# A change to a kernel

A Trainium2 kernel in raw Bass. Each change is traced through the code before it is run; then its result is given, and at the end why.

## The inputs

From the reference program:

~~~python
D_MODEL = 1024
BATCH = 1
SEQ = 512
DEPTH = 1
DEC_BATCH = 1
DEC_SEQ = 32
PAST_LEN = 128
CHUNK = 64
QBLOCK = 128
EPS = 1e-6
NEG_INF = -1e30
A_HEADS = 8
A_HEAD_DIM = 64
A_WIDTH = A_HEADS * A_HEAD_DIM
DECAY_LORA = 64
AAA_LORA = 64
GATE_LORA = 160
A_COLS = 3 * A_WIDTH + DECAY_LORA + AAA_LORA + GATE_LORA
GN_EPS = 64e-5
SPLIT_A = (A_WIDTH, 2 * A_WIDTH, 3 * A_WIDTH, 3 * A_WIDTH + DECAY_LORA,
           3 * A_WIDTH + DECAY_LORA + AAA_LORA)
B_HEADS = 4
B_HEAD_DIM = 64
B_VDIM = 2 * B_HEAD_DIM
B_QK_WIDTH = B_HEADS * 2 * B_HEAD_DIM
B_V_WIDTH = B_HEADS * B_VDIM
B_COLS = 2 * B_QK_WIDTH + B_V_WIDTH
GATE_COLS = 2 * D_MODEL
N_IN = A_COLS + B_COLS + GATE_COLS
SPLIT_IN = (A_COLS, A_COLS + B_QK_WIDTH, A_COLS + 2 * B_QK_WIDTH, A_COLS + B_COLS)
D_FF = ((8 * D_MODEL + 3 * 256 - 1) // (3 * 256)) * 256
kernel_name = 'rwkv7_diffattn_gated_streaming_encoder'
~~~

The reference program's inputs, by name, type and shape:

~~~text
x_prompt: float32 [1, 512, 1024]
x_sample: float32 [1, 32, 1024]
cache_k: float32 [1, 1, 128, 4, 2, 64]
cache_v: float32 [1, 1, 128, 4, 128]
state_wkv: float32 [1, 1, 8, 64, 64]
state_shift: float32 [1, 1, 1, 1824]
norm_mix_pre: float32 [1, 1024]
norm_mix_post: float32 [1, 1024]
norm_ffn_pre: float32 [1, 1024]
norm_ffn_post: float32 [1, 1024]
w_in: float32 [1, 1024, 5408]
b_gate: float32 [1, 2048]
rwkv_mu: float32 [1, 1824]
rwkv_w0: float32 [1, 512]
rwkv_w2: float32 [1, 64, 512]
rwkv_a0: float32 [1, 512]
rwkv_a2: float32 [1, 64, 512]
rwkv_g2: float32 [1, 160, 512]
rwkv_k_k: float32 [1, 512]
rwkv_k_a: float32 [1, 512]
rwkv_r_k: float32 [1, 8, 64]
rwkv_ln_w: float32 [1, 512]
rwkv_ln_b: float32 [1, 512]
diff_lq1: float32 [1, 64]
diff_lk1: float32 [1, 64]
diff_lq2: float32 [1, 64]
diff_lk2: float32 [1, 64]
diff_subln: float32 [1, 128]
w_out_a: float32 [1, 512, 1024]
w_out_b: float32 [1, 512, 1024]
w_o: float32 [1, 1024, 1024]
w_ffn_in: float32 [1, 1024, 5632]
w_ffn_out: float32 [1, 2816, 1024]
~~~

## The kernel

This version passes the check below. Parts that the changes do not touch are left out, as marked.

~~~python
import math
from contextlib import ExitStack
import numpy as np
import concourse.bass as bass
from concourse import mybir
ALU = mybir.AluOpType
ACT = mybir.ActivationFunctionType
AX = mybir.AxisListType
F32 = mybir.dt.float32
F32R = mybir.dt.float32r
P = 128
D = 1024
KT = D // P
SEQ, DEC, PAST = 512, 32, 128
TOK = SEQ + DEC
HALF = TOK // 2
J = TOK + 1
JS = SEQ + 1
CHUNK = 64
NCH = SEQ // CHUNK
EPS = 1e-6
NEG = -1e30
AH, AD = 8, 64
AW = AH * AD
CT = AW // P
GATE_LORA = 160
A_COLS = 3 * AW + 64 + 64 + GATE_LORA
GN_EPS = 64e-5
BH, BD_, BV = 4, 64, 128
BW = BH * BV
N_IN = A_COLS + 3 * BW + 2 * D
D_FF = ((8 * D + 3 * 256 - 1) // (3 * 256)) * 256
FT = D_FF // P
LAM_INIT = 0.8 - 0.6 * math.exp(0.0)
SCALE = BD_ ** -0.5
DECAY = math.exp(-0.5)
LEVELS = [2, 4, 8, 16]
B32 = 32
TILES = [(t * P, P) for t in range(SEQ // P)] + [(SEQ, DEC)]
NT = len(TILES)
SAMPLE = NT - 1
NC = 15
CCOL = [min(P * i, A_COLS - P) for i in range(NC)]
CR, CK, CV, CWA, CG, CG2 = 0, 4, 8, 12, 13, 14
G2P = P - 32
PV_SHIFT, PV_MU, PV_W0, PV_A0, PV_KK, PV_KA, PV_RK, PV_LNW, PV_LNB, PV_BG = 0, 15, 30, 34, 38, 42, 46, 50, 54, 58
PV_N = PV_BG + 2 * KT
K_ID, K_SC = 0, P
K_LS = K_SC + 2 * P
K_NM = K_LS + 2 * B32
K_I32 = K_NM + B32
K_BB = K_I32 + B32
K_ML = K_BB + 4
K_BD = K_ML + len(LEVELS) * 64
K_I64 = K_BD + P
K_SCAN = K_I64 + 64
K_N = K_SCAN + J
# ... lines 58 to 64 left out
    row, col = np.meshgrid(np.arange(P), np.arange(B32), indexing="ij")
# ... lines 66 to 70 left out
    row, col = np.meshgrid(np.arange(P), np.arange(64), indexing="ij")
# ... lines 72 to 80 left out
        c[:, K_SCAN + n * CHUNK] = 0.0
    c[:, K_SCAN + JS] = 0.0
    return c
DENSE = [("qkv", i) for i in range(12)] + [("c", i) for i in range(NC)]
DENSE += [(k, i) for k in ("gB", "gA", "outB", "outA", "wo") for i in range(8)]
FFN_BLOCK0 = len(DENSE)
DENSE += [(("ug", "uv")[i % 2], i // 2) for i in range(2 * FT)]
DENSE += [("down", i) for i in range(8)]
BLOCK = {d: n for n, d in enumerate(DENSE)}
DOWN_PARTS = [(0, 8), (8, 7), (15, 7)]
UNITS, SEGS = [], []
# ... lines 92 to 103 left out
UNIT_END = {u: max(n for n, s in enumerate(SEGS) if s[0] == u) + 1 for u in range(len(UNITS))}
BLOCK_END = {d: max(n for n, s in enumerate(SEGS) if s[1:] == d) + 1 for d in DENSE}
UNIT_OF = {}
# ... lines 107 to 111 left out
BY_TOKENS = -2
def nblocks(t):
    return TILES[t][1] // B32
def both(*step):
    return [("w", *step, g) for g in range(2)] if step[0] not in ("wm", "wd", "wt") else [(*step, g) for g in range(2)]
def invert_rows(t):
    rows = [both("sb0", t), both("xi", t) + both("wt", -1, t)]
    for lv in range(len(LEVELS)):
        rows += [both("wm", lv, t), both("wd", lv, t)]
        if lv + 1 < len(LEVELS) or nblocks(t) > 1:
            rows += [both("wt", lv, t)]
    if nblocks(t) > 1:
        rows += [both("wm", len(LEVELS), t), both("wd", len(LEVELS), t)]
    return rows
def state_rows(t):
    rows = [[s] for s in both("chain0", t)] + [both("q", t), both("ya", t) + both("yb", t)]
    return rows + ([[s] for s in both("chain1", t)] if t < SAMPLE else [])
def post_rows(t):
    return [[(st, t, g) for g in range(2)] for st in ("ymean", "yvar", "yrs")] + [[("yfin", t, g)] for g in range(2)]
def weave(main, *others):
    turns = [r for n in range(max(map(len, others), default=0)) for o in others for r in o[n:n + 1]]
    out = []
    for n, r in enumerate(main):
        out += r
        for x in turns[n * len(turns) // len(main):(n + 1) * len(turns) // len(main)]:
            out += x
    return out
def schedule():
    def dense(kind, i, part=0, parts=1):
        return ("dense", kind, i, part, parts)
    def skew(n, *stages):
        return [(st, i - k) for i in range(n + len(stages) - 1) for k, st in enumerate(stages) if 0 <= i - k < n]
    def first_pair(steps, blocks):
        halves = [("dense", *d, hf, BY_TOKENS) for hf in range(2) for d in blocks]
        return steps[:-2] + halves[:1] + steps[-2:-1] + halves[1:2] + steps[-1:] + halves[2:]
    s = first_pair(skew(NT, "normA", "normB"), [("qkv", 0), ("qkv", 1)]) + [("params",)]
    s += [dense("qkv", i) for i in range(2, 9)]
    s += [("ktok", 0), ("ktok", 1), dense("qkv", 9), ("ktok", 2), ("ktok", 3), dense("qkv", 10), ("ktok", 4), ("cache",)]
    pieces = [dense("c", i, p, 4) for i in range(NC) for p in range(4)]
    heads = [(t, h) for t in range(NT) for h in range(BH)]
    s += [dense("qkv", 11)] + [("vtok", t) for t in range(NT)]
    s += [("attS", *heads[0]), ("attC", *heads[0]), ("attS", *heads[1])]
    left = 0
    for i, th in enumerate(heads):
        s += pieces[:1] + [("attP", *th)] + pieces[1:2]
        if i + 2 < len(heads):
            s += [("attC", *heads[i + 1]), ("attS", *heads[i + 2])]
        elif i + 1 < len(heads):
            s += [("attC", *heads[i + 1])]
        s += pieces[2:3] + [("attO", *th)]
        pieces = pieces[3:]
        while left < NC and (left + 1) * 4 <= (i + 1) * 3 - 3:
            s += [("shift", left)]
            left += 1
    s += pieces + [("oscale",)] + [("shift", i) for i in range(left, NC)]
    gates = [dense(k, i) for k in ("gB", "gA") for i in range(8)]
    quarters = [dense("gB", 2, p, 4) for p in range(4)]
    s += gates[:1] + [("lora",)] + gates[1:2]
    for st in skew(NT, "oA", "ofin"):
        s += [st]
        if st[0] == "ofin":
            s += quarters[:1]
            quarters = quarters[1:]
    s += [("ksquare", c) for c in range(CT)] + gates[3:4] + [("shiftout",)]
    gates = gates[4:]
    s += [("knorm", 0), ("knorm", 1)] + gates[:1] + [("knorm", 2), ("knorm", 3)] + gates[1:3]
    s += [("krsqrt",), ("rwA", 0)] + gates[3:4] + [("rwA", 1), ("rwB", 0)] + gates[4:6] + [("rw2", 0)]
    gates = gates[6:]
    for c in range(1, CT):
        s += gates[:1] + ([("rwA", c + 1)] if c + 1 < CT else []) + [("rwB", c)] + gates[1:2] + [("rw2", c)]
        gates = gates[2:]
    fill = [dense("outB", i, p, 2) for i in range(8) for p in range(2)]
    def filler(n):
        out, fill[:n] = fill[:n], []
        return out
    s += weave([[("init0",)]] + invert_rows(0), [filler(1) for _ in range(7)])
    for t in range(NT):
        s += both("sk", t) + both("tok", t) + both("sb1", t) + both("gv", t) + filler(t < SAMPLE)
        s += both("wu", t) + filler(t in (0, SAMPLE)) + both("e", t)
        if t < SAMPLE:
            s += weave(invert_rows(t + 1), state_rows(t), post_rows(t - 1) if t else [])
        else:
            s += weave(post_rows(t - 1), state_rows(t))
        if t >= SAMPLE - 1:
            s += [("final", t, g) for g in range(2)]
        if t == SAMPLE - 1:
            s += [("init",)]
    for r in post_rows(SAMPLE):
        s += r + filler(1)
    s += [("ysplit", c) for c in range(CT)] + filler(len(fill))
    s += [dense("outA", i) for i in range(8)]
    for r, kind in enumerate(("wo", "down")):
        for i in range(8):
# ... lines 205 to 208 left out
SCHEDULE = schedule()
def fills(step):
    k = step[0]
    if k == "params":
        return ["pv"]
    if k in ("normB", "zC"):
        return ["n0", "n1"]
    if k == "cache":
        return ["ck"]
    if k in ("ktok", "vtok"):
        return [k[0]]
    if k == "attS":
        return ["s0", "s1"]
    if k == "attP":
        return ["pt"]
    if k in ("ofin", "attO"):
        return ["o"]
    if k == "shiftout":
        return ["s"]
    if k == "knorm":
        return ["q0", "q1"]
    if k == "rwA":
        return ["w0", "w1", "a0", "a1"]
    if k == "rw2":
        return ["b0", "b1"]
    if k == "init":
        return ["s"]
    if k == "w":
        return {"tok": ["t0", "t1"], "sb0": ["b0", "b1"], "sb1": ["r0", "r1"], "sk": ["k0", "k1"], "xi": [], "ya": [],
                "gv": ["gv"], "wu": ["wu"], "e": ["e0", "e1"] if step[2] < SAMPLE else ["e0"], "chain0": ["c"],
                "chain1": ["c"], "q": ["q"], "yb": ["y"]}[step[1]]
    if k in ("wm", "wd", "wt"):
        return [k[1]]
    if k == "final":
        return ["f"]
    if k in ("ymean", "yvar"):
        return ["m"]
    if k == "yfin":
        return ["g"]
    if k == "ztok":
        return ["z0", "z1"]
    return []
FILL = {}
for _s in SCHEDULE:
    for _f in fills(_s):
        FILL[(_s, _f)] = len(FILL)
XE = {}
# ... lines 256 to 260 left out
def encoder_kernel(nc, i_, o_):
    ctx = ExitStack()
    phase2 = ExitStack()
    region = ExitStack()
    def sb(name, shape, dt=F32, at=ctx):
        return at.enter_context(nc.sbuf_tensor(name, shape, dt))
    def sem(name):
        return ctx.enter_context(nc.semaphore(name))
# ... lines 269 to 271 left out
    gain = sb("gain", [P, D])
    pv = sb("pv", [P, PV_N])
    pvh = sb("pvh", [P, PV_N])
# ... lines 275 to 281 left out
    oka = sb("oka", [P, CT], at=phase2)
    wa2 = sb("wa2", [P, AW], at=phase2)
# ... lines 284 to 287 left out
    pend = sb("pend", [P, CT, NCH + 1], at=phase2)
    C = sb("C", [P, NC, J + 1], at=phase2)
    dtmp = sb("dtmp", [P, J], at=phase2)
    mb = sb("mb", [P, 8, TOK], at=phase2)
    h_hi = sb("h_hi", [P, KT, TOK], F32R, at=region)
    h_lo = sb("h_lo", [P, KT, TOK], F32R, at=region)
    region.close()
    gt = sb("gt", [P, 2, 4, 2 * P], at=phase2)
    rb = sb("rb", [P, 2, 4, P], at=phase2)
    lt = sb("lt", [P, 2, 4, 2 * B32], at=phase2)
    xp = sb("xp", [P, 2, 4 * B32], at=phase2)
    xb = sb("xb", [P, 2, 4 * B32], at=phase2)
    xt = sb("xt", [P, 2, 4, B32], at=phase2)
# ... lines 301 to 303 left out
    xt64 = sb("xt64", [P, 2, 4, P], at=phase2)
    ag = sb("ag", [P, 2, 4, 2, 64], at=phase2)
    wu = sb("wu", [P, 2, 4, 2, 64], at=phase2)
    sb("a_pad", [P, P], at=phase2)
    mce = gain[:, 0:D // 2].rearrange("p (g b n) -> p g b n", g=2, b=4)
    xe = gain[:, D // 2:D].rearrange("p (g b n) -> p g b n", g=2, b=4)
    o_hi = sb("o_hi", [P, BH, TOK], F32R, at=phase2)
    o_lo = sb("o_lo", [P, BH, TOK], F32R, at=phase2)
    xs = sb("xs", [P, NT, D], at=region)
    xn = sb("xn", [P, 2, D], at=region)
    region.close()
    qkv = sb("qkv", [P, 12, TOK], at=region)
    vtok = sb("vtok", [P, NT, BW], at=region)
    otok = sb("otok", [P, NT, BW], at=region)
    kout = sb("kout", [P, 2, BW], at=region)
    ck_in = sb("ck_in", [P, BW], at=region)
    ckT = sb("ckT", [P, BH, P], at=region)
    cv = sb("cv", [P, BW], at=region)
    pT = sb("pT", [P, 2, BW], at=region)
    lamv = sb("lamv", [P, 5, BD_], at=region)
    lam2 = sb("lam2", [P, 4], at=region)
    nlam = sb("nlam", [P, 1], at=region)
    amax = sb("amax", [P, 4], at=region)
    asum = sb("asum", [P, 4], at=region)
    arec = sb("arec", [P, 4], at=region)
    ossq = sb("ossq", [P, NT * BH], at=region)
    orms = sb("orms", [P, NT * BH], at=region)
    orst = sb("orst", [P, NT * BH], at=region)
    subln = sb("subln", [P, BV], at=region)
    probs = qkv[:, 8:12, :].rearrange("p a t -> p (a t)")[:, 0:4 * BW].rearrange("p (b n t) -> p b n t", b=2, n=2)
    region.close()
    AR = sb("AR", [P, CT, 2, J], at=region)
    bonus = sb("bonus", [P, CT, J], at=region)
    ga = sb("ga", [P, 8, TOK], at=region)
    inner = ExitStack()
    tmp = sb("tmp", [P, 9, J], at=inner)
    inner.close()
    tok = sb("tok", [P, 2, 3, 4, 64], at=inner)
    ebd = sb("ebd", [P, 2, 2, 2, P], at=inner)
    qT = sb("qT", [P, 2, 2, P], at=inner)
    mbd = sb("mbd", [P, 2, 2, 2, P], at=inner)
    sout = dtmp[:, 0:2 * 64].rearrange("p (k v) -> p k v", k=2)
    sio = C[:, CWA, 0:4 * P].rearrange("p (c k) -> p c k", c=CT)
    inner.close()
    y_hi = sb("y_hi", [P, CT, TOK], F32R, at=inner)
    y_lo = sb("y_lo", [P, CT, TOK], F32R, at=inner)
    inner.close()
    region.close()
    phase2.close()
    S = sb("S", [P, FT, 2, TOK], F32R)
# ... lines 354 to 358 left out
    h2_lo = sb("h2_lo", [P, KT, TOK], F32R)
    ftmp = z[:, :, :].rearrange("p t n -> p (t n)")
    f_t, f_s = ftmp[:, 0:TOK], ftmp[:, TOK:2 * TOK]
    dps = [ctx.enter_context(nc.psum_tensor(f"dense{i}", [P, 2, 512], F32)) for i in range(2)]
    side = [ctx.enter_context(nc.psum_tensor(f"side{i}", [P, 512], F32)) for i in range(4)]
    raw_loaded = [sem(f"raw_loaded{i}") for i in range(2)]
    hi_split, w_split = sem("hi_split"), sem("w_split")
# ... lines 366 to 370 left out
    vch, ach, gch = sem("vector_chain"), sem("scalar_chain"), sem("pool_chain")
    stored = sem("stored")
    kout_stored = [sem(f"kout_stored{i}") for i in range(2)]
    names = """ident_loaded x_sq x_normed x_hi cst_loaded small_loaded att_loaded gain_loaded lam_prod lam_exp
        smax sattn o_rms o_scaled o_hi_done last_done shifted lora_a kinv shift_set rw_w rw_kk ksq ksqrt
        rw_g rw_p rw_gm rw_e2 rw_bo rw_done zeroed init_loaded g2_zeroed xb_init xp_init xe_set xb_last x64_diag x64_set
        y_sq y_rs y_aff y_hi_done y_done mixed
        mix_hi mix_done x1_loaded gain2_loaded z_sq z_sum zrms zres xrms xnorm z_hi f_tanh f_hi f_lo"""
    s_ = {n: sem(n) for n in names.split()}
    x_sems = [sem(f"x_loaded{t}") for t in range(NT)]
    def bank(step, f):
        return side[FILL[(step, f)] % 4]
    def open_bank(pe, step, f):
        n = FILL[(step, f)]
        if n >= 4:
            pe.wait_ge(drained[n % 4], n // 4)
        return side[n % 4]
    def full_bank(eng, step, f):
        n = FILL[(step, f)]
        eng.wait_ge(filled, n + 1)
        return side[n % 4]
    def drain_sem(step, f):
        return drained[FILL[(step, f)] % 4]
    def landed(eng, step, f):
        n = FILL[(step, f)]
        eng.wait_ge(drained[n % 4], n // 4 + 1)
    def block_full(eng, d):
        eng.wait_ge(seg_done, BLOCK_END[d])
        return dps[BLOCK[d] % 2]
    def block_sem(d):
        return dense_read[BLOCK[d] % 2]
    def block_landed(eng, d):
        eng.wait_ge(dense_read[BLOCK[d] % 2], BLOCK[d] // 2 + 1)
    class Chain:
        def __init__(self, eng, s):
            self.eng, self.s, self.count = eng, s, {}
        def __call__(self, ins):
            self.mark(ins, self.s, "")
        def mark(self, ins, s, name):
            self.count[name] = self.count.get(name, 0) + 1
            ins.then_inc(s, 1)
            self.eng.wait_ge(s, self.count[name])
    def x_rows(t):
        return i_["x_prompt"][0, t * P:(t + 1) * P, :] if t < SAMPLE else i_["x_sample"][0, :, :]
    def y_rows(t):
        return o_["y_prompt"][0, t * P:(t + 1) * P, :] if t < SAMPLE else o_["y_sample"][0, :, :]
# ... lines 417 to 424 left out
    def state_landed(eng, t, ch, g):
        if ch:
            landed(eng, ("w", "chain0", t, g), "c")
        elif t == SAMPLE:
            landed(eng, ("init",), "s")
        elif t:
            landed(eng, ("w", "chain1", t - 1, g), "c")
        else:
            eng.wait_ge(s_["zeroed"], 1)
    def key_tiles(t):
        return [(kt * P, P) for kt in range(t + 1)] if t < SAMPLE else [(0, PAST), (PAST, DEC)]
    def chunks(t):
        return [(c, CHUNK) for c in range(2)] if t < SAMPLE else [(0, DEC)]
    def first(t):
        return TILES[t][0] if t < SAMPLE else JS
    N_SMALL, N_ATT = 16, 7
    @block.sync
    def _(sp):
        def rows(ap2, r0, n):
            sp.dma_start(pv_rows[r0:r0 + n, :], ap2).then_inc(s_["small_loaded"], 16)
# ... lines 445 to 466 left out
        for u, (kind, n, part) in enumerate(UNITS):
# ... lines 468 to 497 left out
    def _(pool):
        def split(slot):
            nc.gpsimd.tensor_scalar(w_hi[:, slot, :], w_raw[:, slot, :], 1.0, 0.0, ALU.mult, ALU.add).then_inc(hi_split, 1)
        def split_lo(slot):
            nc.gpsimd.tensor_tensor(w_lo[:, slot, :], w_raw[:, slot, :], w_hi[:, slot, :].bitcast(F32),
                                    ALU.subtract).then_inc(w_split, 1)
        def unit(u):
            pool.wait_ge(raw_loaded[u % 2], 16 * (u // 2 + 1))
            if u >= 2:
                pool.wait_ge(seg_done, UNIT_END[u - 2])
            split(u % 2)
            pool.wait_ge(hi_split, u + 1)
            split_lo(u % 2)
        G = Chain(pool, gch)
        ready = [0]
        def units_up_to(u):
            for v in range(ready[0], min(u + 1, len(UNITS))):
                unit(v)
            ready[0] = max(ready[0], u + 1)
# ... lines 517 to 565 left out
    def ffn_mm(pe, three, b, u):
        for n in range(KT):
            ins = three(dps[b % 2], w_hi[:, u % 2, n * P:(n + 1) * P], w_lo[:, u % 2, n * P:(n + 1) * P],
                        h2_hi[:, n, :], h2_lo[:, n, :], n == 0, n == KT - 1)
        ins.then_inc(seg_done, 1)
# ... lines 571 to 573 left out
        heads = [(c, p) for c in range(2) for p in range(2)]
# ... lines 575 to 610 left out
        st = step[1]
# ... lines 612 to 629 left out
        elif st in ("sb1", "sk"):
# ... lines 631 to 670 left out
        elif st in ("chain0", "chain1"):
# ... lines 672 to 713 left out
    def _(pe):
        count = [0]
        def close(ins, step, f):
            assert FILL[(step, f)] == count[0], (step, f)
            count[0] += 1
            ins.then_inc(filled, 1)
        def three(acc, whi, wlo, rhi, rlo, first, final, halves=(0, 1)):
            for n, (w, r) in enumerate(((whi, rhi), (whi, rlo), (wlo, rhi))):
                for hf in halves:
                    ins = pe.matmul(acc[:, hf, 0:HALF], w, r[:, hf * HALF:(hf + 1) * HALF],
                                    start=first and n == 0, stop=final and n == 2)
            return ins
        def dense(kind, i, part, parts_):
            d = (kind, i)
            b = BLOCK[d]
            if parts_ == BY_TOKENS:
                landed(pe, ("normB" if kind == "qkv" else "zC", (2, SAMPLE)[part]), "n1")
                pe.wait_ge(s_["x_sq" if kind == "qkv" else "xrms"], NT)
            if kind == "outB":
                landed(pe, ("ofin", SAMPLE), "o")
            if b >= 2 and part == 0:
                pe.wait_ge(dense_read[b % 2], b // 2)
            acc = dps[b % 2]
            parts = UNIT_OF[d]
            for p, (u, seg) in enumerate(parts):
                pe.wait_ge(w_split, u + 1)
                if kind in ("outA", "outB"):
                    hi, lo = (y_hi, y_lo) if kind == "outA" else (o_hi, o_lo)
                    ops = [(k * 256 + (i % 2) * P, hi[:, k, :], lo[:, k, :]) for k in range(CT)]
                elif kind == "wo":
                    ops = [(k * P, S[:, k, 0, :], S[:, k, 1, :]) for k in range(KT)]
                elif kind == "down":
                    k0, kn = DOWN_PARTS[p]
                    ops = [(k * P, S[:, k0 + k, 0, :], S[:, k0 + k, 1, :]) for k in range(kn)]
                else:
                    hi, lo = (h2_hi, h2_lo) if kind in ("ug", "uv") else (h_hi, h_lo)
                    ops = [(k * P, hi[:, k, :], lo[:, k, :]) for k in range(KT)]
                here = range(len(ops) * part // parts_, len(ops) * (part + 1) // parts_) if parts_ > 0 else range(len(ops))
                for n in here:
                    if kind == "outA" and i == 0:
                        pe.wait_ge(s_["y_done"], 2 * (n + 1))
                    if kind == "wo" and i == 0:
                        pe.wait_ge(s_["mix_done"], n + 1)
                    if kind == "down" and i == 0:
                        pe.wait_ge(s_["f_lo"], DOWN_PARTS[p][0] + n + 1)
                    c, rh, rl = ops[n]
                    ins = three(acc, w_hi[:, u % 2, c:c + P], w_lo[:, u % 2, c:c + P], rh, rl,
                                p == 0 and n == 0, p == len(parts) - 1 and n == len(ops) - 1,
                                (0, 1) if parts_ > 0 else (part,))
                if part == abs(parts_) - 1:
                    ins.then_inc(seg_done, 1)
        def transposes(step, f, pieces):
            b = open_bank(pe, step, f)
            for c0, src in pieces:
                n, m = src.shape[0], src.shape[1]
                ins = pe.transpose(b[0:m, c0:c0 + n], src, ident[0:n, 0:n])
            close(ins, step, f)
        pe.wait_ge(s_["ident_loaded"], 16)
        for step in SCHEDULE:
# ... lines 773 to 836 left out
            elif k == "ofin":
                t0, n = TILES[step[1]]
                pe.wait_ge(s_["o_scaled"], step[1] + 1)
                transposes(step, "o", [(h * n, otok[0:n, step[1], h * BV:(h + 1) * BV]) for h in range(BH)])
            elif k == "shiftout":
                pe.wait_ge(s_["last_done"], 1)
                transposes(step, "s", [(0, last[:, :, :].rearrange("p g c -> p (g c)"))])
            elif k == "knorm":
                c = step[1]
                pe.wait_ge(s_["ksq"], c + 1)
                for i, (a, b_) in enumerate(((0, HALF), (HALF, J))):
                    b = open_bank(pe, step, f"q{i}")
# ... lines 849 to 915 left out
    def _(act):
        A = Chain(act, ach)
        n_stored = [0]
        f_act = nc.scalar.activation
        def store(dst, src):
            act.dma_start(dst, src).then_inc(stored, 16)
            n_stored[0] += 1
        def drain(ins, step, f):
            ins.then_inc(drain_sem(step, f), 1)
        def halves(hi, step, f, t0, n, name, k0):
            b = full_bank(act, step, f)
            f_act(hi[:, k0:k0 + 4, t0:t0 + n], b[:, 0:4 * n].rearrange("p (k n) -> p k n", k=4), ACT.Copy).then_inc(
                s_[name], 1)
        act.dma_start(ident[:, :], i_["cst"][:, K_ID:K_ID + P]).then_inc(s_["ident_loaded"], 16)
        for step in SCHEDULE:
# ... lines 931 to 978 left out
            elif k == "attP":
                _, t, h = step
                n = TILES[t][1]
                pb = (t * BH + h) % 2
                b = full_bank(act, step, "pt")
                if t < SAMPLE:
                    drain(f_act(pT[:, pb, 0:(t + 1) * n], b[:, 0:(t + 1) * n], ACT.Copy), step, "pt")
                else:
                    f_act(pT[:, pb, 0:n], b[:, 0:n], ACT.Copy).then_inc(ach, 1)
                    A.count[""] = A.count.get("", 0) + 1
                    drain(f_act(pT[0:DEC, pb, n:2 * n], b[0:DEC, n:2 * n], ACT.Copy), step, "pt")
# ... lines 990 to 1008 left out
                    dst = o_[name][0, 0, 0]
                    store(dst[0:14 * P].rearrange("(r c) -> r c", c=P), lastT[g * NC:g * NC + 14, :])
                    store(dst[14 * P:A_COLS].rearrange("(r c) -> r c", c=A_COLS - 14 * P), lastT[g * NC + 14:g * NC + 15, G2P:P])
            elif k == "lora":
                act.wait_ge(s_["shifted"], NC)
                A(f_act(C[0:64, CWA, 1:1 + J], C[0:64, CWA, 1:1 + J], ACT.Tanh))
                A(f_act(C[:, CG, 1:1 + J], C[:, CG, 1:1 + J], ACT.Tanh, scale=0.5))
                A.mark(f_act(C[G2P:P, CG2, 1:1 + J], C[G2P:P, CG2, 1:1 + J], ACT.Tanh, scale=0.5), s_["lora_a"], "lora_a")
            elif k == "ksquare":
                c = step[1]
                act.wait_ge(s_["shifted"], NC)
                if c == 0:
                    landed(act, ("ofin", SAMPLE), "o")
                    act.wait_ge(stored, 16 * n_stored[0])
                    for m in range(2):
                        act.wait_ge(kout_stored[m], 16 * (3 - m))
                A.mark(f_act(AR[:, c, 0, :], C[:, CK + c, 1:1 + J], ACT.Square, scale=pv[:, PV_KK + c:PV_KK + c + 1]),
                       s_["ksq"], "ksq")
            elif k == "krsqrt":
                act.wait_ge(s_["kinv"], CT)
                for c in range(CT):
                    A.mark(f_act(AR[:, c, 0, :], AR[:, c, 0, :], ACT.Sqrt), s_["ksqrt"], "ksqrt")
# ... lines 1031 to 1053 left out
                act.wait_ge(s_["rw_gm"], c + 1)
                A(f_act(t0, t0, ACT.Exp))
                A.mark(f_act(t2, t2, ACT.Exp, scale=-1.0), s_["rw_e2"], "rw_e2")
            elif k == "init0":
                act.wait_ge(s_["zeroed"], 1)
                src = i_["state_wkv"][0, 0].rearrange("(c p) v k -> p v c k", p=2)
                for p in range(2):
                    act.dma_start(sio[64 * p:64 * p + 64, :, 64 * p:64 * p + 64], src[p]).then_inc(s_["init_loaded"], 16)
            elif k == "w":
                _, st, t, g = step
# ... lines 1064 to 1159 left out
                def pair(j, before):
                    act.wait_ge(seg_done, j * 2 + (FFN_SEG0 + 1))
                    if before:
                        act.wait_ge(dense_read[FFN_BLOCK0 % 2], j + FFN_BLOCK0 // 2)
                    f_act(f_t.rearrange("p (a b) -> p a b", a=2), pa[:, :, 0:HALF], ACT.Tanh, scale=0.5).then_inc(
                        s_["f_tanh"], 1)
                    act.wait_ge(dense_read[(FFN_BLOCK0 + 1) % 2], j + ((FFN_BLOCK0 + 1) // 2 + 1))
                    dst = S[:, bass.ds(j, 1), 0, :] if before else S[:, 0:1, 0, :]
                    f_act(dst, f_s.unsqueeze(1), ACT.Copy, scale=0.5).then_inc(s_["f_hi"], 1)
# ... lines 1169 to 1171 left out
            elif k == "dense":
# ... lines 1173 to 1185 left out
                elif kind == "c":
                    f_act(C[:, i, 1:1 + HALF], acc[:, 0, 0:HALF], ACT.Copy)
                    f_act(C[:, i, 1 + HALF:1 + SEQ], acc[:, 1, 0:SEQ - HALF], ACT.Copy)
                    f_act(C[:, i, 1 + JS:1 + J], acc[:, 1, SEQ - HALF:HALF], ACT.Copy).then_inc(block_sem(d), 1)
                elif kind in ("gA", "gB"):
                    col = PV_BG + i + (KT if kind == "gB" else 0)
                    dst = (mb if kind == "gB" else ga)[:, i, :].rearrange("p (a b) -> p a b", a=2)
                    f_act(dst, acc[:, :, 0:HALF], ACT.Tanh, scale=0.5, bias=pvh[:, col:col + 1]).then_inc(block_sem(d), 1)
                elif kind in ("wo", "down"):
                    if d == ("wo", 0):
                        act.wait_ge(s_["mix_done"], 8)
# ... lines 1197 to 1209 left out
    def _(dve):
        V = Chain(dve, vch)
        vec = nc.vector
        def drain(ins, step, f):
            ins.then_inc(drain_sem(step, f), 1)
        def rw_slots(c):
            return [tmp[:, sl, :] for sl in (3 * (c % 2), 3 * (c % 2) + 1, 3 * (c % 2) + 2, 6, 7, 8)]
        def low(hi, lo, step, f, t0, n, name, count, k0):
            b = full_bank(dve, step, f)
            dve.wait_ge(s_[name], count)
            drain(vec.tensor_tensor(lo[:, k0:k0 + 4, t0:t0 + n], b[:, 0:4 * n].rearrange("p (k n) -> p k n", k=4),
                                    hi[:, k0:k0 + 4, t0:t0 + n].bitcast(F32), ALU.subtract), step, f)
        def expand(lv, t, g):
            n, nb, s = TILES[t][1], nblocks(t), LEVELS[lv]
            src = xp[0:n, g, :].rearrange("p (b u s) -> p b u s", u=2, s=s)[:, :, 0, :]
            V.mark(vec.tensor_tensor(xe[0:n, g, 0:nb, :].rearrange("p b (j s) -> p b j s", s=s),
                                     src.unsqueeze(1).broadcast_to([n, nb, 64 // s, s]),
                                     cst[0:n, K_BB:K_BB + nb].unsqueeze(2).unsqueeze(3).broadcast_to([n, nb, 64 // s, s]),
                                     ALU.mult), s_["xe_set"], "xe_set")
        for step in SCHEDULE:
            k = step[0]
            if k == "params":
                landed(dve, step, "pv")
                V(vec.memset(C[:, :, 0:1], 0.0))
                V.mark(vec.tensor_copy(C[:, :, JS:JS + 1], pv[:, PV_SHIFT:PV_SHIFT + NC].unsqueeze(2)),
                       s_["shift_set"], "shift_set")
            elif k == "normA":
                t = step[1]
# ... lines 1238 to 1313 left out
                V(vec.tensor_tensor(dtmp[:, :], C[:, i, 0:J], C[:, i, 1:1 + J], ALU.subtract))
                V.mark(vec.scalar_tensor_tensor(out=C[:, i, 1:1 + J], in0=dtmp[:, :], scalar=pv[:, PV_MU + i:PV_MU + i + 1],
                                                in1=C[:, i, 1:1 + J], op0=ALU.mult, op1=ALU.add), s_["shifted"], "shifted")
            elif k == "shiftout":
                V.mark(vec.tensor_scalar(oka[:, :], pv[:, PV_KA:PV_KA + CT], -1.0, 1.0, ALU.mult, ALU.add),
                       s_["last_done"], "last_done")
            elif k == "lora":
                dve.wait_ge(s_["lora_a"], 1)
                V(vec.tensor_scalar(C[:, CG, 1:1 + J], C[:, CG, 1:1 + J], 0.5, 0.5, ALU.mult, ALU.add))
                V(vec.tensor_scalar(C[G2P:P, CG2, 1:1 + J], C[G2P:P, CG2, 1:1 + J], 0.5, 0.5, ALU.mult, ALU.add))
            elif k == "knorm":
# ... lines 1325 to 1360 left out
                          step, f"b{i}")
                V.mark(vec.tensor_tensor(kx, kx, t2, ALU.mult), s_["rw_done"], "rw_done")
            elif k == "init0":
                V(vec.memset(sio[:, :, :], 0.0))
                V(vec.memset(ebd[:, :, :, :], 0.0))
                V.mark(vec.memset(mbd[:, :, :, :, :], 0.0), s_["zeroed"], "zeroed")
            elif k == "init":
# ... lines 1368 to 1541 left out
            elif k == "dense":
                _, kind, i, part, parts = step
                d = (kind, i)
                if part < abs(parts) - 1 or kind in ("ug", "uv"):
                    continue
                if kind == "outB":
                    block_landed(dve, ("gB", i))
                    acc = block_full(dve, d)
                    m2 = mb[:, i, :].rearrange("p (a b) -> p a b", a=2)
                    vec.scalar_tensor_tensor(out=m2, in0=m2, scalar=1.0, in1=acc[:, :, 0:HALF], op0=ALU.add,
                                             op1=ALU.mult).then_inc(block_sem(d), 1)
                elif kind == "outA":
                    block_landed(dve, ("gA", i))
                    acc = block_full(dve, d)
                    ga2 = ga[:, i, :].rearrange("p (a b) -> p a b", a=2)
                    vec.scalar_tensor_tensor(out=ga2, in0=ga2, scalar=1.0, in1=acc[:, :, 0:HALF], op0=ALU.add,
# ... lines 1558 to 1567 left out
_INS = ["x_prompt", "x_sample", "cache_k", "cache_v", "state_wkv", "state_shift", "norm_mix_pre", "norm_mix_post",
# ... lines 1569 to 1571 left out
_OUTS = [("y_prompt", (1, SEQ, D)), ("y_sample", (1, DEC, D)), ("k_prompt", (1, 1, SEQ, BH, 2, BD_)),
# ... lines 1573 to 1575 left out
def kernel(**inputs):
# ... lines 1577 to 1580 left out
    for name in _INS:
        a = np.ascontiguousarray(inputs[name])
        arrays[f"in_{name}"] = a
        ins[name] = nc.dram_tensor(f"in_{name}", a.shape, F32, kind="ExternalInput").ap()
    arrays["in_cst"] = constants()
    ins["cst"] = nc.dram_tensor("in_cst", (P, K_N), F32, kind="ExternalInput").ap()
    for name, shape in _OUTS:
        outs[name] = nc.dram_tensor(f"out_{name}", shape, F32, kind="ExternalOutput").ap()
# ... lines 1589 to 1592 left out
~~~

## The check

Each version is built for the chip and then run in the instruction-level simulator with its race detector on. The run must end, and the outputs must be finite and agree with the reference within bounds. A version can fail by a data race, a semaphore race, a deadlock, NaN or inf, wrong values, a read of memory that it has not written, or a refusal by the build. The simulator fills memory that was never written with NaN and refuses most reads of bytes that still belong to an earlier tile.

## Change 1, to the kernel above

~~~diff
--- before.py
+++ after.py
@@ -81,7 +81,8 @@
         c[:, K_SCAN + n * CHUNK] = 0.0
     c[:, K_SCAN + JS] = 0.0
     return c
-DENSE = [("qkv", i) for i in range(12)] + [("c", i) for i in range(NC)]
+C_ORDER = [CWA] + [CK + c for c in range(CT)] + [CG, CG2] + [b + c for c in range(CT) for b in (CR, CV)]
+DENSE = [("c", i) for i in C_ORDER] + [("qkv", i) for i in range(12)]
 DENSE += [(k, i) for k in ("gB", "gA", "outB", "outA", "wo") for i in range(8)]
 FFN_BLOCK0 = len(DENSE)
 DENSE += [(("ug", "uv")[i % 2], i // 2) for i in range(2 * FT)]
@@ -144,52 +145,59 @@
     def first_pair(steps, blocks):
         halves = [("dense", *d, hf, BY_TOKENS) for hf in range(2) for d in blocks]
         return steps[:-2] + halves[:1] + steps[-2:-1] + halves[1:2] + steps[-1:] + halves[2:]
-    s = first_pair(skew(NT, "normA", "normB"), [("qkv", 0), ("qkv", 1)]) + [("params",)]
-    s += [dense("qkv", i) for i in range(2, 9)]
+    def spread(n, places):
+        return [(i + 1) * n // places - i * n // places for i in range(places)]
+    s = first_pair(skew(NT, "normA", "normB"), [("c", i) for i in C_ORDER[:2]]) + [("params",)]
+    beside = {
+        2: [("shift", CWA), ("loraW",), ("shift", CK), ("ksquare", 0)],
+        3: [("shift", CK + 1), ("ksquare", 1), ("knorm", 0)],
+        4: [("shift", CK + 2), ("ksquare", 2), ("knorm", 1)],
+        5: [("shift", CK + 3), ("ksquare", 3), ("knorm", 2)],
+        6: [("shift", CG), ("knorm", 3), ("krsqrt",)],
+        7: [("shift", CG2), ("rwA", 0)],
+        8: [("shift", CR), ("rwB", 0), ("rwA", 1)],
+        9: [("shift", CV)],
+        10: [("shift", CR + 1), ("rw2", 0), ("rwB", 1)],
+        11: [("shift", CV + 1), ("rwA", 2)],
+        12: [("shift", CR + 2), ("rw2", 1), ("rwB", 2)],
+        13: [("shift", CV + 2), ("rwA", 3)],
+        14: [("shift", CR + 3), ("rw2", 2), ("rwB", 3)],
+        15: [("shift", CV + 3)],
+        16: [("rw2", 3)],
+        17: [("loraG",), ("shiftout",)],
+    }
+    for n in range(2, NC + 9):
+        s += [dense(*DENSE[n])] + beside.get(n, [])
     s += [("ktok", 0), ("ktok", 1), dense("qkv", 9), ("ktok", 2), ("ktok", 3), dense("qkv", 10), ("ktok", 4), ("cache",)]
-    pieces = [dense("c", i, p, 4) for i in range(NC) for p in range(4)]
+    s += [dense("qkv", 11)] + [("vtok", t) for t in range(NT)]
+    pieces = [dense("gB", i, p, 4) for i in range(8) for p in range(4)]
     heads = [(t, h) for t in range(NT) for h in range(BH)]
-    s += [dense("qkv", 11)] + [("vtok", t) for t in range(NT)]
+    turns = spread(len(pieces), 3 * len(heads))
+    def piece():
+        n = turns.pop(0)
+        out, pieces[:n] = pieces[:n], []
+        return out
     s += [("attS", *heads[0]), ("attC", *heads[0]), ("attS", *heads[1])]
-    left = 0
     for i, th in enumerate(heads):
-        s += pieces[:1] + [("attP", *th)] + pieces[1:2]
+        s += piece() + [("attP", *th)] + piece()
+        if i + 1 < len(heads):
+            s += [("attC", *heads[i + 1])]
         if i + 2 < len(heads):
-            s += [("attC", *heads[i + 1]), ("attS", *heads[i + 2])]
-        elif i + 1 < len(heads):
-            s += [("attC", *heads[i + 1])]
-        s += pieces[2:3] + [("attO", *th)]
-        pieces = pieces[3:]
-        while left < NC and (left + 1) * 4 <= (i + 1) * 3 - 3:
-            s += [("shift", left)]
-            left += 1
-    s += pieces + [("oscale",)] + [("shift", i) for i in range(left, NC)]
-    gates = [dense(k, i) for k in ("gB", "gA") for i in range(8)]
-    quarters = [dense("gB", 2, p, 4) for p in range(4)]
-    s += gates[:1] + [("lora",)] + gates[1:2]
-    for st in skew(NT, "oA", "ofin"):
-        s += [st]
-        if st[0] == "ofin":
-            s += quarters[:1]
-            quarters = quarters[1:]
-    s += [("ksquare", c) for c in range(CT)] + gates[3:4] + [("shiftout",)]
-    gates = gates[4:]
-    s += [("knorm", 0), ("knorm", 1)] + gates[:1] + [("knorm", 2), ("knorm", 3)] + gates[1:3]
-    s += [("krsqrt",), ("rwA", 0)] + gates[3:4] + [("rwA", 1), ("rwB", 0)] + gates[4:6] + [("rw2", 0)]
-    gates = gates[6:]
-    for c in range(1, CT):
-        s += gates[:1] + ([("rwA", c + 1)] if c + 1 < CT else []) + [("rwB", c)] + gates[1:2] + [("rw2", c)]
-        gates = gates[2:]
-    fill = [dense("outB", i, p, 2) for i in range(8) for p in range(2)]
+            s += [("attS", *heads[i + 2])]
+        s += piece() + [("attO", *th)]
+    s += [("oscale",)]
+    fill = [dense("gA", i, p, 4) for i in range(8) for p in range(4)] + [dense("outB", i, p, 2) for i in range(8) for p in range(2)]
     def filler(n):
         out, fill[:n] = fill[:n], []
         return out
-    s += weave([[("init0",)]] + invert_rows(0), [filler(1) for _ in range(7)])
+    for st in skew(NT, "oA", "ofin"):
+        s += [st] + filler(1)
+    s += weave([[("init0",)]] + invert_rows(0), [filler(1) for _ in range(8)])
     for t in range(NT):
-        s += both("sk", t) + both("tok", t) + both("sb1", t) + both("gv", t) + filler(t < SAMPLE)
-        s += both("wu", t) + filler(t in (0, SAMPLE)) + both("e", t)
+        s += both("sk", t) + both("tok", t) + filler(1) + both("sb1", t) + both("gv", t) + filler(1)
+        s += both("wu", t) + filler(1) + both("e", t) + filler(1)
         if t < SAMPLE:
-            s += weave(invert_rows(t + 1), state_rows(t), post_rows(t - 1) if t else [])
+            s += weave(invert_rows(t + 1), state_rows(t), post_rows(t - 1) if t else [], [filler(1) for _ in range(4)])
         else:
             s += weave(post_rows(t - 1), state_rows(t))
         if t >= SAMPLE - 1:
@@ -198,7 +206,8 @@
             s += [("init",)]
     for r in post_rows(SAMPLE):
         s += r + filler(1)
-    s += [("ysplit", c) for c in range(CT)] + filler(len(fill))
+    s += filler(len(fill))
+    s += [("ysplit", c) for c in range(CT)]
     s += [dense("outA", i) for i in range(8)]
     for r, kind in enumerate(("wo", "down")):
         for i in range(8):
@@ -248,6 +257,7 @@
     if k == "ztok":
         return ["z0", "z1"]
     return []
+SHIFT_AT = {c: n + 1 for n, c in enumerate(x[1] for x in SCHEDULE if x[0] == "shift")}
 FILL = {}
 for _s in SCHEDULE:
     for _f in fills(_s):
@@ -262,6 +272,7 @@
     ctx = ExitStack()
     phase2 = ExitStack()
     region = ExitStack()
+    inner = ExitStack()
     def sb(name, shape, dt=F32, at=ctx):
         return at.enter_context(nc.sbuf_tensor(name, shape, dt))
     def sem(name):
@@ -288,13 +299,35 @@
     pend = sb("pend", [P, CT, NCH + 1], at=phase2)
     C = sb("C", [P, NC, J + 1], at=phase2)
     dtmp = sb("dtmp", [P, J], at=phase2)
-    mb = sb("mb", [P, 8, TOK], at=phase2)
     h_hi = sb("h_hi", [P, KT, TOK], F32R, at=region)
     h_lo = sb("h_lo", [P, KT, TOK], F32R, at=region)
     region.close()
+    mb = sb("mb", [P, 8, TOK], at=phase2)
+    ga = sb("ga", [P, 8, TOK], at=phase2)
+    AR = sb("AR", [P, CT, 2, J], at=phase2)
+    bonus = sb("bonus", [P, CT, J], at=phase2)
+    mce = gain[:, 0:D // 2].rearrange("p (g b n) -> p g b n", g=2, b=4)
+    xe = gain[:, D // 2:D].rearrange("p (g b n) -> p g b n", g=2, b=4)
+    lt = wa2[:, :].rearrange("p (g h n) -> p g h n", g=2, h=4)
+    sout = dtmp[:, 0:2 * 64].rearrange("p (k v) -> p k v", k=2)
+    sio = C[:, CWA, 0:4 * P].rearrange("p (c k) -> p c k", c=CT)
+    xs = sb("xs", [P, NT, D], at=region)
+    xn = sb("xn", [P, 2, D], at=region)
+    region.close()
+    qkv = sb("qkv", [P, 12, TOK], at=region)
+    vtok = sb("vtok", [P, NT, BW], at=region)
+    ckT = sb("ckT", [P, BH, P], at=region)
+    cv = sb("cv", [P, BW], at=region)
+    kout = sb("kout", [P, 2, BW], at=region)
+    ck_in = sb("ck_in", [P, BW], at=region)
+    lamv = sb("lamv", [P, 5, BD_], at=region)
+    sb("wkv_pad", [P, 448], at=region)
+    probs = qkv[:, 8:12, :].rearrange("p a t -> p (a t)")[:, 0:4 * BW].rearrange("p (b n t) -> p b n t", b=2, n=2)
+    region.close()
+    o_hi = sb("o_hi", [P, BH, TOK], F32R, at=phase2)
+    o_lo = sb("o_lo", [P, BH, TOK], F32R, at=phase2)
     gt = sb("gt", [P, 2, 4, 2 * P], at=phase2)
     rb = sb("rb", [P, 2, 4, P], at=phase2)
-    lt = sb("lt", [P, 2, 4, 2 * B32], at=phase2)
     xp = sb("xp", [P, 2, 4 * B32], at=phase2)
     xb = sb("xb", [P, 2, 4 * B32], at=phase2)
     xt = sb("xt", [P, 2, 4, B32], at=phase2)
@@ -304,50 +337,29 @@
     xt64 = sb("xt64", [P, 2, 4, P], at=phase2)
     ag = sb("ag", [P, 2, 4, 2, 64], at=phase2)
     wu = sb("wu", [P, 2, 4, 2, 64], at=phase2)
-    sb("a_pad", [P, P], at=phase2)
-    mce = gain[:, 0:D // 2].rearrange("p (g b n) -> p g b n", g=2, b=4)
-    xe = gain[:, D // 2:D].rearrange("p (g b n) -> p g b n", g=2, b=4)
-    o_hi = sb("o_hi", [P, BH, TOK], F32R, at=phase2)
-    o_lo = sb("o_lo", [P, BH, TOK], F32R, at=phase2)
-    xs = sb("xs", [P, NT, D], at=region)
-    xn = sb("xn", [P, 2, D], at=region)
+    lam2 = sb("lam2", [P, 4], at=phase2)
+    nlam = sb("nlam", [P, 1], at=phase2)
+    amax = sb("amax", [P, 4], at=phase2)
+    asum = sb("asum", [P, 4], at=phase2)
+    arec = sb("arec", [P, 4], at=phase2)
+    ossq = sb("ossq", [P, NT * BH], at=phase2)
+    orms = sb("orms", [P, NT * BH], at=phase2)
+    orst = sb("orst", [P, NT * BH], at=phase2)
+    subln = sb("subln", [P, BV], at=phase2)
+    tmp = sb("tmp", [P, 9, J], at=region)
     region.close()
-    qkv = sb("qkv", [P, 12, TOK], at=region)
-    vtok = sb("vtok", [P, NT, BW], at=region)
-    otok = sb("otok", [P, NT, BW], at=region)
-    kout = sb("kout", [P, 2, BW], at=region)
-    ck_in = sb("ck_in", [P, BW], at=region)
-    ckT = sb("ckT", [P, BH, P], at=region)
-    cv = sb("cv", [P, BW], at=region)
-    pT = sb("pT", [P, 2, BW], at=region)
-    lamv = sb("lamv", [P, 5, BD_], at=region)
-    lam2 = sb("lam2", [P, 4], at=region)
-    nlam = sb("nlam", [P, 1], at=region)
-    amax = sb("amax", [P, 4], at=region)
-    asum = sb("asum", [P, 4], at=region)
-    arec = sb("arec", [P, 4], at=region)
-    ossq = sb("ossq", [P, NT * BH], at=region)
-    orms = sb("orms", [P, NT * BH], at=region)
-    orst = sb("orst", [P, NT * BH], at=region)
-    subln = sb("subln", [P, BV], at=region)
-    probs = qkv[:, 8:12, :].rearrange("p a t -> p (a t)")[:, 0:4 * BW].rearrange("p (b n t) -> p b n t", b=2, n=2)
-    region.close()
-    AR = sb("AR", [P, CT, 2, J], at=region)
-    bonus = sb("bonus", [P, CT, J], at=region)
-    ga = sb("ga", [P, 8, TOK], at=region)
-    inner = ExitStack()
-    tmp = sb("tmp", [P, 9, J], at=inner)
+    gst = sb("gst", [P, 2, TOK], at=region)
+    otok = sb("otok", [P, NT, BW], at=inner)
+    pT = sb("pT", [P, 2, BW], at=inner)
     inner.close()
     tok = sb("tok", [P, 2, 3, 4, 64], at=inner)
     ebd = sb("ebd", [P, 2, 2, 2, P], at=inner)
     qT = sb("qT", [P, 2, 2, P], at=inner)
     mbd = sb("mbd", [P, 2, 2, 2, P], at=inner)
-    sout = dtmp[:, 0:2 * 64].rearrange("p (k v) -> p k v", k=2)
-    sio = C[:, CWA, 0:4 * P].rearrange("p (c k) -> p c k", c=CT)
     inner.close()
-    y_hi = sb("y_hi", [P, CT, TOK], F32R, at=inner)
-    y_lo = sb("y_lo", [P, CT, TOK], F32R, at=inner)
-    inner.close()
+    region.close()
+    y_hi = sb("y_hi", [P, CT, TOK], F32R, at=region)
+    y_lo = sb("y_lo", [P, CT, TOK], F32R, at=region)
     region.close()
     phase2.close()
     S = sb("S", [P, FT, 2, TOK], F32R)
@@ -359,6 +371,7 @@
     h2_lo = sb("h2_lo", [P, KT, TOK], F32R)
     ftmp = z[:, :, :].rearrange("p t n -> p (t n)")
     f_t, f_s = ftmp[:, 0:TOK], ftmp[:, TOK:2 * TOK]
+    gates = nc.dram_tensor("gates", [2 * KT, P, TOK], F32, kind="Internal").ap()
     dps = [ctx.enter_context(nc.psum_tensor(f"dense{i}", [P, 2, 512], F32)) for i in range(2)]
     side = [ctx.enter_context(nc.psum_tensor(f"side{i}", [P, 512], F32)) for i in range(4)]
     raw_loaded = [sem(f"raw_loaded{i}") for i in range(2)]
@@ -371,8 +384,9 @@
     vch, ach, gch = sem("vector_chain"), sem("scalar_chain"), sem("pool_chain")
     stored = sem("stored")
     kout_stored = [sem(f"kout_stored{i}") for i in range(2)]
+    gate_stored = [sem(f"gate_stored{i}") for i in range(2)]
     names = """ident_loaded x_sq x_normed x_hi cst_loaded small_loaded att_loaded gain_loaded lam_prod lam_exp
-        smax sattn o_rms o_scaled o_hi_done last_done shifted lora_a kinv shift_set rw_w rw_kk ksq ksqrt
+        smax sattn o_rms o_scaled o_hi_done shifted lora_a kinv shift_set rw_w rw_kk ksq ksqrt lora_g mb_loaded ga_loaded
         rw_g rw_p rw_gm rw_e2 rw_bo rw_done zeroed init_loaded g2_zeroed xb_init xp_init xe_set xb_last x64_diag x64_set
         y_sq y_rs y_aff y_hi_done y_done mixed
         mix_hi mix_done x1_loaded gain2_loaded z_sq z_sum zrms zres xrms xnorm z_hi f_tanh f_hi f_lo"""
@@ -727,8 +741,8 @@
             d = (kind, i)
             b = BLOCK[d]
             if parts_ == BY_TOKENS:
-                landed(pe, ("normB" if kind == "qkv" else "zC", (2, SAMPLE)[part]), "n1")
-                pe.wait_ge(s_["x_sq" if kind == "qkv" else "xrms"], NT)
+                landed(pe, ("normB" if kind == "c" else "zC", (2, SAMPLE)[part]), "n1")
+                pe.wait_ge(s_["x_sq" if kind == "c" else "xrms"], NT)
             if kind == "outB":
                 landed(pe, ("ofin", SAMPLE), "o")
             if b >= 2 and part == 0:
@@ -839,7 +853,7 @@
                 pe.wait_ge(s_["o_scaled"], step[1] + 1)
                 transposes(step, "o", [(h * n, otok[0:n, step[1], h * BV:(h + 1) * BV]) for h in range(BH)])
             elif k == "shiftout":
-                pe.wait_ge(s_["last_done"], 1)
+                pe.wait_ge(s_["shifted"], NC)
                 transposes(step, "s", [(0, last[:, :, :].rearrange("p g c -> p (g c)"))])
             elif k == "knorm":
                 c = step[1]
@@ -980,6 +994,8 @@
                 _, t, h = step
                 n = TILES[t][1]
                 pb = (t * BH + h) % 2
+                if (t, h) == (0, 0):
+                    act.wait_ge(s_["rw_done"], CT)
                 b = full_bank(act, step, "pt")
                 if t < SAMPLE:
                     drain(f_act(pT[:, pb, 0:(t + 1) * n], b[:, 0:(t + 1) * n], ACT.Copy), step, "pt")
@@ -1009,19 +1025,16 @@
                     dst = o_[name][0, 0, 0]
                     store(dst[0:14 * P].rearrange("(r c) -> r c", c=P), lastT[g * NC:g * NC + 14, :])
                     store(dst[14 * P:A_COLS].rearrange("(r c) -> r c", c=A_COLS - 14 * P), lastT[g * NC + 14:g * NC + 15, G2P:P])
-            elif k == "lora":
-                act.wait_ge(s_["shifted"], NC)
-                A(f_act(C[0:64, CWA, 1:1 + J], C[0:64, CWA, 1:1 + J], ACT.Tanh))
+            elif k == "loraW":
+                act.wait_ge(s_["shifted"], SHIFT_AT[CWA])
+                A.mark(f_act(C[0:64, CWA, 1:1 + J], C[0:64, CWA, 1:1 + J], ACT.Tanh), s_["lora_a"], "lora_a")
+            elif k == "loraG":
+                act.wait_ge(s_["shifted"], max(SHIFT_AT[CG], SHIFT_AT[CG2]))
                 A(f_act(C[:, CG, 1:1 + J], C[:, CG, 1:1 + J], ACT.Tanh, scale=0.5))
-                A.mark(f_act(C[G2P:P, CG2, 1:1 + J], C[G2P:P, CG2, 1:1 + J], ACT.Tanh, scale=0.5), s_["lora_a"], "lora_a")
+                A.mark(f_act(C[G2P:P, CG2, 1:1 + J], C[G2P:P, CG2, 1:1 + J], ACT.Tanh, scale=0.5), s_["lora_g"], "lora_g")
             elif k == "ksquare":
                 c = step[1]
-                act.wait_ge(s_["shifted"], NC)
-                if c == 0:
-                    landed(act, ("ofin", SAMPLE), "o")
-                    act.wait_ge(stored, 16 * n_stored[0])
-                    for m in range(2):
-                        act.wait_ge(kout_stored[m], 16 * (3 - m))
+                act.wait_ge(s_["shifted"], SHIFT_AT[CK + c])
                 A.mark(f_act(AR[:, c, 0, :], C[:, CK + c, 1:1 + J], ACT.Square, scale=pv[:, PV_KK + c:PV_KK + c + 1]),
                        s_["ksq"], "ksq")
             elif k == "krsqrt":
@@ -1054,6 +1067,10 @@
                 act.wait_ge(s_["rw_gm"], c + 1)
                 A(f_act(t0, t0, ACT.Exp))
                 A.mark(f_act(t2, t2, ACT.Exp, scale=-1.0), s_["rw_e2"], "rw_e2")
+            elif k == "init":
+                for m in range(2):
+                    act.wait_ge(gate_stored[m], 16 * KT)
+                act.dma_start(ga[:, :, :], gates[KT:2 * KT].rearrange("i p t -> p i t")).then_inc(s_["ga_loaded"], 16)
             elif k == "init0":
                 act.wait_ge(s_["zeroed"], 1)
                 src = i_["state_wkv"][0, 0].rearrange("(c p) v k -> p v c k", p=2)
@@ -1189,8 +1206,17 @@
                     f_act(C[:, i, 1 + JS:1 + J], acc[:, 1, SEQ - HALF:HALF], ACT.Copy).then_inc(block_sem(d), 1)
                 elif kind in ("gA", "gB"):
                     col = PV_BG + i + (KT if kind == "gB" else 0)
-                    dst = (mb if kind == "gB" else ga)[:, i, :].rearrange("p (a b) -> p a b", a=2)
-                    f_act(dst, acc[:, :, 0:HALF], ACT.Tanh, scale=0.5, bias=pvh[:, col:col + 1]).then_inc(block_sem(d), 1)
+                    n = i + (KT if kind == "gA" else 0)
+                    if n == 0:
+                        act.wait_ge(s_["rw_done"], CT)
+                    if n >= 2:
+                        act.wait_ge(gate_stored[n % 2], 16 * (n // 2))
+                    f_act(gst[:, n % 2, :].rearrange("p (a b) -> p a b", a=2), acc[:, :, 0:HALF], ACT.Tanh, scale=0.5,
+                          bias=pvh[:, col:col + 1]).then_inc(block_sem(d), 1)
+                    block_landed(act, d)
+                    act.dma_start(gates[n], gst[:, n % 2, :]).then_inc(gate_stored[n % 2], 16)
+                    if n == 2 * KT - 1:
+                        act.dma_start(mb[:, :, :], gates[0:KT].rearrange("i p t -> p i t")).then_inc(s_["mb_loaded"], 16)
                 elif kind in ("wo", "down"):
                     if d == ("wo", 0):
                         act.wait_ge(s_["mix_done"], 8)
@@ -1231,6 +1257,7 @@
             if k == "params":
                 landed(dve, step, "pv")
                 V(vec.memset(C[:, :, 0:1], 0.0))
+                V(vec.tensor_scalar(oka[:, :], pv[:, PV_KA:PV_KA + CT], -1.0, 1.0, ALU.mult, ALU.add))
                 V.mark(vec.tensor_copy(C[:, :, JS:JS + 1], pv[:, PV_SHIFT:PV_SHIFT + NC].unsqueeze(2)),
                        s_["shift_set"], "shift_set")
             elif k == "normA":
@@ -1314,11 +1341,8 @@
                 V(vec.tensor_tensor(dtmp[:, :], C[:, i, 0:J], C[:, i, 1:1 + J], ALU.subtract))
                 V.mark(vec.scalar_tensor_tensor(out=C[:, i, 1:1 + J], in0=dtmp[:, :], scalar=pv[:, PV_MU + i:PV_MU + i + 1],
                                                 in1=C[:, i, 1:1 + J], op0=ALU.mult, op1=ALU.add), s_["shifted"], "shifted")
-            elif k == "shiftout":
-                V.mark(vec.tensor_scalar(oka[:, :], pv[:, PV_KA:PV_KA + CT], -1.0, 1.0, ALU.mult, ALU.add),
-                       s_["last_done"], "last_done")
-            elif k == "lora":
-                dve.wait_ge(s_["lora_a"], 1)
+            elif k == "loraG":
+                dve.wait_ge(s_["lora_g"], 1)
                 V(vec.tensor_scalar(C[:, CG, 1:1 + J], C[:, CG, 1:1 + J], 0.5, 0.5, ALU.mult, ALU.add))
                 V(vec.tensor_scalar(C[G2P:P, CG2, 1:1 + J], C[G2P:P, CG2, 1:1 + J], 0.5, 0.5, ALU.mult, ALU.add))
             elif k == "knorm":
@@ -1361,6 +1385,9 @@
                           step, f"b{i}")
                 V.mark(vec.tensor_tensor(kx, kx, t2, ALU.mult), s_["rw_done"], "rw_done")
             elif k == "init0":
+                dve.wait_ge(stored, 16 * (4 + NT))
+                for m in range(2):
+                    dve.wait_ge(kout_stored[m], 16 * (3 - m))
                 V(vec.memset(sio[:, :, :], 0.0))
                 V(vec.memset(ebd[:, :, :, :], 0.0))
                 V.mark(vec.memset(mbd[:, :, :, :, :], 0.0), s_["zeroed"], "zeroed")
@@ -1545,13 +1572,13 @@
                 if part < abs(parts) - 1 or kind in ("ug", "uv"):
                     continue
                 if kind == "outB":
-                    block_landed(dve, ("gB", i))
+                    dve.wait_ge(s_["mb_loaded"], 16)
                     acc = block_full(dve, d)
                     m2 = mb[:, i, :].rearrange("p (a b) -> p a b", a=2)
                     vec.scalar_tensor_tensor(out=m2, in0=m2, scalar=1.0, in1=acc[:, :, 0:HALF], op0=ALU.add,
                                              op1=ALU.mult).then_inc(block_sem(d), 1)
                 elif kind == "outA":
-                    block_landed(dve, ("gA", i))
+                    dve.wait_ge(s_["ga_loaded"], 16)
                     acc = block_full(dve, d)
                     ga2 = ga[:, i, :].rearrange("p (a b) -> p a b", a=2)
                     vec.scalar_tensor_tensor(out=ga2, in0=ga2, scalar=1.0, in1=acc[:, :, 0:HALF], op0=ALU.add,
~~~

### Trace

**Step 1. The diff in order.**
- `DENSE`: the `c` blocks come first in `C_ORDER`, then `qkv`; this moves dense PSUM parity and weight units.
- `schedule`: shift, ksquare, knorm and rw steps move beside the c and qkv blocks; gB quarters go into attention; gA and outB become filler.
- `SHIFT_AT`: a 1-based position for each shift.
- SBUF: `mb`, `ga`, `AR`, `bonus` sit after the closed h region; `lt` aliases `wa2`; `o_hi` and the wkv buffers overlay `qkv`; `gst`, `otok`, `pT` overlay `tmp`; `y_hi`, `y_lo` overlay `gst` and `tok`.
- DRAM `gates`; semaphores `gate_stored`, `mb_loaded`, `ga_loaded`, `lora_g`; `last_done` removed.
- PE: BY_TOKENS now tests `c`; shiftout waits on `shifted`.
- ACT: `rw_done` waits, split lora, gate spill and reload, `init`.
- DVE: `oka` moves to params, loraG, new init0 waits, outB and outA wait on the loads.

**Step 2. Do the PE blocks follow `DENSE`?** The first pair takes n=0,1 (CWA, CK). The loop runs n=2..23: n=14 is CV+3, n=15 is qkv 0, n=23 is qkv 8. Then come qkv 9, 10, 11, gB, gA, outB, outA, which is `DENSE` order. `pe.wait_ge(dense_read[b % 2], b // 2)` therefore counts correctly: b=2 needs one drain of bank 0, b=15 needs seven of bank 1. The total is unchanged, so `FFN_BLOCK0` stands.

**Step 3. Are shifts placed after their blocks?** Shift CWA and shift CK follow n=2, and their blocks are n=0 and 1. Shift CR (n=7) runs beside n=8; shift CV+3 (n=14) runs beside n=15. `SHIFT_AT` gives CWA 1, CK 2, CK+3 5, CG 6, CG2 7. DVE increments in that order, so ksquare 0 waits for 2 and loraW for 1. Neither depends on a later step.

**Step 4. Does `AR` overwrite live h?** `h_hi` and `h_lo` take 2·8·544·4 = 34816 bytes. `mb` and `ga` take 34816. `AR` begins exactly past h, so an early ksquare write is clear. `mb` and `ga` do lie on h, so they must not be filled before the last gate matmul. The mb load follows the drain of gA 7, the last reader of h, and the ga load comes later still.

**Step 5. Is the gate spill ordered?** For n≥2 the wait is `gate_stored[n % 2], 16 * (n // 2)`: n=2 waits 16 on slot 0, n=9 waits 64 on slot 1, n=15 waits 112. `block_landed(act, d)` precedes each store, so the DMA reads finished data. The mb load at n=15 has no wait of its own. Is it reading unlanded rows? The n=14 wait proves stores 0,2,..,12 and the n=15 wait proves 1,3,..,13, so rows 0..7 have landed. The Trainium skill's DMA page warns against two in-flight DMAs sharing one semaphore; each slot has one outstanding store.

**Step 6. Does `init` come after gA 7?** `fill` holds 32 gA and 16 outB pieces. The ofin skew takes 10, the weave takes 8, and each t<4 takes up to 8: 26 after t=0, 34 after t=1. gA ends during t=1; `init` follows t=3. `16 * KT` = 128 per slot matches eight stores each. outB starts only at piece 33, after the mb load.

**Step 7. Attention buffers over `tmp`.** `tmp` is 9·545·4 = 19620 bytes. `gst` takes 4352, `otok` up to 14592, `pT` up to 18688. ACT waits `rw_done` CT before gB 0 and before the first attP. The last rw2 is at n=16, earlier on every engine, so no cycle forms. `ebd` (10496..14592) lands on `otok`, but DVE's init0 follows ofin's `low`, which waited for PE's transposes.

**Step 8. Buffers over `qkv`.** The region is 26112+10240+2048+2048+4096+2048+1280+1792 = 49664. `o_hi` and `o_lo` cover 17408 bytes, inside the q and k part, written after `o_scaled`. The wkv buffers reach `vtok` and `kout`, whose stores may be reading; DVE's init0 waits `stored` 16·9 and both `kout_stored`, and ACT's init0 waits `zeroed`. Four shift stores are printed (two per g); the five vtok stores are left out. Whether `lam2` starts past `lamv` depends on three left-out allocations; the pad suggests it does.

**Step 9. `y_hi` over `gst`.** `y_hi` covers offsets 0..8704, on `gst` and part of `tok`. ACT already waited both `gate_stored` at 128 in `init`, and ysplit comes last. The tok and mbd overlap existed before, at another offset.

**Step 10. rw order.** Old: rwA(c+1), rwB(c), rw2(c). New: rwB(0), rwA(1), rw2(0). Tmp slots 6, 7, 8 are shared between columns, and rw2 reads `t2` from rwB. Would rwA(1) overwrite a shared slot? The rwA body is left out; its own three slots alternate with c. rwA(2) still follows rw2(0), as before. This stays open.

**Step 11. Removed waits.** ksquare's wait protected `AR` over otok and kout; `AR` now has its own bytes. `last_done` followed the DVE shifts; the 15th `shifted` mark is likewise at the end of them. loraG comes after rw2 3, but DVE's init0 and later marks follow it. Hidden waits on `shifted` at NC inside rw steps, if any, would block; none is printed.

**Step 12. Later overlays.** `S` takes 22·2·544·4 = 95744 bytes; rows 0..7 end at 34816, before `mb` at 37148 or more. The buffers after S now cover the end of `AR`, `bonus`, `o_hi` and wkv buffers. outB now finishes by t=3, long before yfin of the sample tile, so a load of x1 that waited only for outB would be early. The issuing lines are left out.

**Step 13. Space and operands.** The phase2 peak, less unseen constants, is about 169344 against about 169968 before, so it does not grow. `lt` has 2·4·64 = 512 columns, matching `wa2`. The gate copies are ACT reads of PSUM into SBUF, and the DMAs touch only SBUF and DRAM, which is legal.

**Step 14. Weighing.** No printed line fails. The riskiest new access is the mb reload from `gates`, closed by `act.wait_ge(gate_stored[n % 2], 16 * (n // 2))` at n=14 and 15. The leftover risk is a hidden overlay or the rwA scratch; a race would be the first form. The forecast is a pass.

Verdict before the run: it passes the check (chance of passing: 66 in 100).

### Result

The version passed the check. It also gave the right result on a Trainium2 chip.

## Why change 1 passed

A near version read memory that it had not written, or went out of bounds:

~~~text
RuntimeError: Attempt to read data for sbuf tensor oka (id: 19) accessed memory that's uninitialized
~~~

From that version to this one:

~~~diff
--- before.py
+++ after.py
@@ -387,5 +387,5 @@
     gate_stored = [sem(f"gate_stored{i}") for i in range(2)]
     names = """ident_loaded x_sq x_normed x_hi cst_loaded small_loaded att_loaded gain_loaded lam_prod lam_exp
-        smax sattn o_rms o_scaled o_hi_done last_done shifted lora_a kinv shift_set rw_w rw_kk ksq ksqrt lora_g mb_loaded ga_loaded
+        smax sattn o_rms o_scaled o_hi_done shifted lora_a kinv shift_set rw_w rw_kk ksq ksqrt lora_g mb_loaded ga_loaded
         rw_g rw_p rw_gm rw_e2 rw_bo rw_done zeroed init_loaded g2_zeroed xb_init xp_init xe_set xb_last x64_diag x64_set
         y_sq y_rs y_aff y_hi_done y_done mixed
@@ -854,5 +854,5 @@
                 transposes(step, "o", [(h * n, otok[0:n, step[1], h * BV:(h + 1) * BV]) for h in range(BH)])
             elif k == "shiftout":
-                pe.wait_ge(s_["last_done"], 1)
+                pe.wait_ge(s_["shifted"], NC)
                 transposes(step, "s", [(0, last[:, :, :].rearrange("p g c -> p (g c)"))])
             elif k == "knorm":
@@ -1258,4 +1258,5 @@
                 landed(dve, step, "pv")
                 V(vec.memset(C[:, :, 0:1], 0.0))
+                V(vec.tensor_scalar(oka[:, :], pv[:, PV_KA:PV_KA + CT], -1.0, 1.0, ALU.mult, ALU.add))
                 V.mark(vec.tensor_copy(C[:, :, JS:JS + 1], pv[:, PV_SHIFT:PV_SHIFT + NC].unsqueeze(2)),
                        s_["shift_set"], "shift_set")
@@ -1341,7 +1342,4 @@
                 V.mark(vec.scalar_tensor_tensor(out=C[:, i, 1:1 + J], in0=dtmp[:, :], scalar=pv[:, PV_MU + i:PV_MU + i + 1],
                                                 in1=C[:, i, 1:1 + J], op0=ALU.mult, op1=ALU.add), s_["shifted"], "shifted")
-            elif k == "shiftout":
-                V.mark(vec.tensor_scalar(oka[:, :], pv[:, PV_KA:PV_KA + CT], -1.0, 1.0, ALU.mult, ALU.add),
-                       s_["last_done"], "last_done")
             elif k == "loraG":
                 dve.wait_ge(s_["lora_g"], 1)
~~~

The easiest place to break was `oka`. Change 1 moves the rw steps beside the c and qkv blocks: `("rwA", 0)` at n=7, `("rw2", 3)` at 16. `("shiftout",)` now stands at 17; in the kernel before the change it stood ahead of `knorm` and `rwA`, and that order protected its DVE write of `oka`.

The near version kept that write under `shiftout`, after every rw step, and the simulator reported `sbuf tensor oka` uninitialized. The reading line is left out; an rw step is the likely reader.

The new line under `params`, `V(vec.tensor_scalar(oka[:, :], pv[:, PV_KA:PV_KA + CT], -1.0, 1.0, ALU.mult, ALU.add))`, follows `landed(dve, step, "pv")` and precedes all rw steps in `SCHEDULE`. `V` waits on the increment of the write, so later DVE instructions follow its completion. The Trainium skill's Vector engine page says that the drain alone does not make a same-engine read after write safe.

With the write moved, PE's `shiftout` waits on `shifted` at `NC` in place of `last_done`, which is the count after all 15 shift marks.

The deciding rule, from the message and the code: a write must precede its first read in the new order. The version passed the check and was right on the chip.

The trace in hindsight. The forecast was right. Step 11 came nearest: it examined the lost `last_done`, but no step asked whether `oka` is written before the rw steps; step 1 only lists its move.

Step 11 is false in "protected `AR` over otok and kout": the old `AR` was 17440 bytes at the region's start, inside `qkv` (26112); `tmp`, at about 43568 to 63188, covered part of otok and all of kout.

The totals in step 13 cannot be recounted from the printed lines alone: the printed buffers from `oka` on sum to 164736 and 165360. Each total is 4608 higher, which is the size that the left-out buffers between `xt` and `xt64` have if `lam2` starts where `wkv_pad` ends. The fall of 624 in these sums stands either way.

Steps 8, 10, 11 and 12 rested partly on left-out lines: `lam2`, the rwA scratch, hidden `shifted` waits, the x1 load. The pass settles these for the check, and the chip run gave the right result.

To carry over. When a schedule change moves consumers earlier, find for each small constant they read the step that writes it, and check that this step still comes before the first consumer and that its completion is waited on.
